# A change to a kernel

A Trainium2 kernel in Tile for eight cores. Each change is traced through the code before it is run; then its result is given, and at the end why.

## The inputs

From the reference program:

~~~python
D_MODEL = 2048
BATCH = 1
SEQ = 256
DEPTH = 2
GRID_W = 64
CTX_LEN = 256
HEAD_DIM = 128
GDN_HEADS = 8
NA_HEADS = 8
GDN_WIDTH = GDN_HEADS * HEAD_DIM
NA_WIDTH = NA_HEADS * HEAD_DIM
GDN_CONV = 5
GDN_CHUNK = 64
NA_KH = 8
NA_KW = 16
SC_CONV = 3
FFN_HIDDEN = -(-8 * D_MODEL // (3 * 256)) * 256
ROPE_THETA = 10000.0
NORM_EPS = 1e-6
EVEN_SEGS = (GDN_WIDTH, GDN_WIDTH, NA_WIDTH, NA_WIDTH, 2 * GDN_HEADS, 2 * GDN_HEADS, GDN_WIDTH, NA_WIDTH, GDN_WIDTH)
N_CTX_SEGS = 6
kernel_name = 'hybrid_gdn_natten_shortconv_dit'
_drawn_inputs = setup_float32
def setup_float32(seed: int = 0) -> dict:
    key = jax.random.key(0)
    ks = iter(jax.random.split(key, 32))
    n_even, n_odd = (DEPTH + 1) // 2, DEPTH // 2
    f32 = jnp.float32
    d = D_MODEL
    def normal(shape, scale):
        return jax.random.normal(next(ks), shape, f32) * scale
    def gain(shape):
        return 1.0 + normal(shape, 0.02)
    dt = jnp.exp(jax.random.uniform(next(ks), (n_even, 2, GDN_HEADS), f32,
                                    minval=math.log(1e-3), maxval=math.log(1e-1)))
    a_log = jnp.log(jax.random.uniform(next(ks), (n_even, 2, GDN_HEADS), f32, minval=1.0, maxval=16.0))
    mix_w = GDN_WIDTH + NA_WIDTH
    return {
        'x': normal((BATCH, SEQ, d), 1.0),
        'c': normal((BATCH, d), 1.0),
        'ctx': normal((BATCH, CTX_LEN, d), 1.0),
        'c_ctx': normal((d,), 1.0),
        'ada_w': normal((DEPTH, d, 6 * d), 0.5 * d ** -0.5),
        'ada_b': normal((DEPTH, 6 * d), 0.02),
        'norm_mix': gain((DEPTH, d)),
        'norm_ffn': gain((DEPTH, d)),
        'ffn_w_gate': normal((DEPTH, d, FFN_HIDDEN), d ** -0.5),
        'ffn_w_up': normal((DEPTH, d, FFN_HIDDEN), d ** -0.5),
        'ffn_w_down': normal((DEPTH, FFN_HIDDEN, d), FFN_HIDDEN ** -0.5),
        'final_norm': gain((d,)),
        'ev_w_in': normal((n_even, d, sum(EVEN_SEGS)), d ** -0.5),
        'ev_conv': normal((n_even, GDN_CONV, 3 * GDN_WIDTH), GDN_CONV ** -0.5),
        'ev_a_log': a_log,
        'ev_dt_bias': dt + jnp.log(-jnp.expm1(-dt)),
        'ev_gdn_norm': gain((n_even, HEAD_DIM)),
        'ev_rpb': normal((n_even, NA_HEADS, 2 * NA_KH - 1, 2 * NA_KW - 1), 0.1),
        'ev_w_out': normal((n_even, mix_w, d), mix_w ** -0.5),
        'od_w_in': normal((n_odd, d, 3 * d), d ** -0.5),
        'od_conv': normal((n_odd, SC_CONV, d), SC_CONV ** -0.5),
        'od_w_out': normal((n_odd, d, d), d ** -0.5),
    }
def setup_float32(seed=0):
    import zlib
    import numpy as np
    out = dict(_drawn_inputs(seed))
    spreads = {}
    factors = {'norm_mix': 4.565,
     'norm_ffn': 7.271,
     'final_norm': 2.784,
     'ev_gdn_norm': 8.0,
     'ev_rpb': 8.0}
    for name, (base, spread) in spreads.items():
        noise = np.random.default_rng([zlib.crc32(name.encode()), seed]).standard_normal(out[name].shape)
        drawn = base * np.exp(spread * noise) if base else spread * noise
        out[name] = jnp.asarray(drawn.astype(out[name].dtype))
    for name, factor in factors.items():
        out[name] = (out[name] * factor).astype(out[name].dtype)
    return out
def setup_inputs():
    return {k: jnp.asarray(v).astype(jnp.bfloat16) for k, v in setup_float32(0).items()}
~~~

## The kernel

This version passes the check below. Parts that the changes do not touch are left out, as marked.

~~~python
import math
import numpy as np
import concourse.bass as bass
from concourse import mybir
bf = mybir.dt.bfloat16
f32 = mybir.dt.float32
i32 = mybir.dt.int32
AF = mybir.ActivationFunctionType
ALU = mybir.AluOpType
AX = mybir.AxisListType
ALL = ("core_a", "core_b", "hbm")
G8 = [list(range(8))]
P = 128
D = 2048
EPS = 1e-6
# ... lines 16 to 35 left out
def _constants():
# ... lines 37 to 43 left out
    c["lev"] = _bf16(np.concatenate(lev, axis=1))
# ... lines 45 to 47 left out
    ang = np.concatenate([(t // 64)[:, None] * inv, (t % 64)[:, None] * inv], axis=-1).astype(np.float32)
# ... lines 49 to 53 left out
    c["rope_b"] = _bf16(np.concatenate([np.concatenate([cos, cos], 0), np.concatenate([sin, sin], 0), rot], axis=1))
# ... lines 55 to 59 left out
class Chains:
# ... lines 61 to 64 left out
    def run(self):
        while self.cs:
# ... lines 67 to 75 left out
            (r, _), c = best
# ... lines 77 to 92 left out
def kernel(tc, ins, outs):
    nc = tc.nc
    ins = {k: v[:] for k, v in ins.items()}
    V, S, T, GP, SP = nc.vector, nc.scalar, nc.tensor, nc.gpsimd, nc.sync
# ... lines 97 to 102 left out
    from contextlib import ExitStack
    with ExitStack() as es:
        pc = es.enter_context(tc.sbuf_pool(name="pc", bufs=1))
        pw = es.enter_context(tc.sbuf_pool(name="pw", bufs=1))
        pg_stack = ExitStack()
        pt = pg_stack.enter_context(tc.sbuf_pool(name="pt", bufs=2))
        pd = pg_stack.enter_context(tc.sbuf_pool(name="pd", bufs=1))
        pp = es.enter_context(tc.psum_pool(name="pp", bufs=1))
        loads = []
        depth = [4]
        after = []
# ... lines 114 to 122 left out
        def mm_ps(name="mm"):
            return pp.tile([P, 512], f32, name=name, tag="mm", bufs=3)
        def g_ps(name="g", dt=f32):
            return pp.tile([P, 512 if dt == f32 else 1024], dt, name=name, tag="gg", bufs=3)
        def l_ps(name="l", dt=f32):
            return pp.tile([P, 512 if dt == f32 else 1024], dt, name=name, tag="lv", bufs=2)
        NB = dict(G=11, F=8, D=6)
        SHP = dict(G=[P, 2048], F=[P, 4 * 704], D=[P, D])
        hist = {k: [] for k in NB}
        pend = []
        class Ld:
            def __init__(self, tag, name, src, n=None, rows=P, width=None):
                self.tag, self.name, self.src, self.n, self.rows, self.width = tag, name, src, n, rows, width
                self.t, self.ret = None, False
                pend.append(self)
            def emit(self):
                t = pw.tile(SHP[self.tag], bf, name=self.name, tag=self.tag, bufs=NB[self.tag])
                hist[self.tag].append(self)
                self.t = t[:] if self.n is None else t[:].rearrange("p (k n) -> p k n", n=self.n)
                if self.src is None:
                    return
                if self.rows < P:
                    GP.memset(self.t[self.rows:P, :], 0.0)
                    load(self.t[0:self.rows], self.src)
                elif self.tag == "F":
                    for i in range(2):
                        load(self.t[:, 2 * i:2 * i + 2], self.src[:, 2 * i:2 * i + 2])
                else:
                    load(self.t, self.src)
# ... lines 152 to 179 left out
        for T_ in (2, 3, 0, 1):
            src = (xin, cin)[T_ // 2]
            xtok[T_] = Ld("G", f"tok{T_}", src[(T_ % 2) * P:(T_ % 2) * P + P, :])
# ... lines 183 to 185 left out
        def load_ada(l, s):
            return [Ld("G", f"ada{l}{s}{h}", aw[l].rearrange("(k p) n -> p k n", p=P)[:, h * 8:h * 8 + 8, bass.ds(pid * 256 + s * D, 256)], n=256) for h in range(2)]
        def wk(lds, kt):
            return lds[kt // 8].t[:, kt % 8, :]
        def load_cols256(name, src):
            return [Ld("G", f"{name}{h}", src[:, h * 8:h * 8 + 8], n=256) for h in range(2)]
        def load_gate_up(l):
            return {(nm, h): Ld("F", f"{nm}{l}{h}", ins["ffn_w_" + nm][l].rearrange("(k p) n -> p k n", p=P)[:, h * 4:h * 4 + 4, :], n=704)
                    for h in range(4) for nm in ("gate", "up")}
        def load_down(l):
            return [Ld("D", f"down{l}{j}", ins["ffn_w_down"][l, j * P:j * P + (P if j < 5 else 64), :], rows=P if j < 5 else 64) for j in range(6)]
# ... lines 197 to 208 left out
        ones_f = pc.tile([P, P], f32, name="ones_f")
        GP.memset(ones_f[:], 1.0)
        zer_f = pd.tile([P, P], f32, name="zer_f")
        GP.memset(zer_f[:], 0.0)
        tri = pc.tile([P, 3 * P], f32, name="tri")
        triU, triL, identf = tri[:, 0:P], tri[:, P:2 * P], tri[:, 2 * P:3 * P]
# ... lines 215 to 220 stand in the diff
        GP.affine_select(out=flip[:, 0:64], in_=ones_f[:, 0:64], pattern=[[1, 64]], compare_op=ALU.is_equal, fill=0.0, base=-63, channel_multiplier=1)
        GP.affine_select(out=flip[:, 64:P], in_=ones_f[:, 64:P], pattern=[[1, 64]], compare_op=ALU.is_equal, fill=0.0, base=64 - 191, channel_multiplier=1)
        negm = pd.tile([P, 2, P], f32, name="negm")
        for d in range(2):
            GP.affine_select(out=negm[:, d, :], in_=zer_f[:], pattern=[[1 - 2 * d, P]], compare_op=ALU.is_ge, fill=-1e30, base=-1, channel_multiplier=2 * d - 1)
        ones_b = pc.tile([P, 2], bf, name="ones_b")
        V.memset(ones_b[:], 1.0)
        h_t = [Ld("D", f"h{i}", None, n=512) for i in range(4)]
        xr_t = [Ld("F", f"xr{i}", None) for i in range(8)]
# ... lines 230 to 234 left out
        SEG = dict(ka=0, va=1024, kb=2048, vb=3072, qa=4128, qb=5152, za=6176)
        wseg = {}
        def load_seg(sg):
            wseg[sg] = Ld("G", "w_" + sg, wi[:, :, bass.ds(pid * P + SEG[sg], P)], n=P)
# ... lines 239 to 248 left out
        def na_bias():
# ... lines 250 to 256 left out
            GP.tensor_tensor(out=biasm[:], in0=biasm[:], in1=namask[:].unsqueeze(1).to_broadcast([P, 2, 256]), op=ALU.add)
# ... lines 258 to 266 left out
        load_seg("qa")
        load_seg("kb")
        Fn(na_bias)
        for sg in ("vb", "qb", "za"):
            load_seg(sg)
        Fn(lambda: SP.dma_start(out=xown[:], in_=xin.rearrange("(t p) n -> p t n", p=P)[:, :, bass.ds(pid * 256, 256)]))
# ... lines 273 to 279 stand in the diff
        hold_b = Hold()
        down0 = load_down(0)
        wada1.update({s: load_ada(1, s) for s in (4, 3, 5)})
        odw = ins["od_w_in"][0].rearrange("(k p) n -> p k n", p=P)
        wod = {s: load_cols256(f"od{s}", odw[:, :, bass.ds(pid * 256 + s * D, 256)]) for s in (1, 2, 0)}
        wodo = load_cols256("odo", ins["od_w_out"][0].rearrange("(k p) n -> p k n", p=P))
        gu1 = load_gate_up(1)
# ... lines 287 to 321 stand in the diff
        V.memset(wz[:], 0.0)
        def warm(n, lhsT, rhs):
            wps = g_ps("warm")
            for _ in range(n):
                T.matmul(wps[:, 0:rhs.shape[-1]], lhsT=lhsT, rhs=rhs, start=True, stop=True)
        warm(28, wz[:, 0:P], wz[:])
        ps = g_ps("vt_ps", bf)
        T.transpose(ps[:, 0:P], vrow[:], ident[:])
        vt = pc.tile([P, 87], f32, name="vt")
        V.tensor_copy(out=vt[:], in_=ps[:, 0:87])
        wz2 = pd.tile([P, 512], bf, name="wz2")
        V.tensor_scalar(out=wz2[:], in0=wz[:], scalar1=vt[:, 0:1], scalar2=None, op0=ALU.mult)
        warm(9, wz2[:, 0:P], wz2[:])
        csf = pd.tile([P, 2, 16], f32, name="csf")
        cs = pc.tile([P, 4, 16], bf, name="cs")
        S.activation(out=csf[:].rearrange("p a b -> p (a b)"), in_=vt[:, 0:32], func=AF.Silu)
        V.tensor_copy(out=cs[:, 0:2, :], in_=csf[:])
        V.tensor_tensor(out=cs[:, 2:4, :], in0=csf[:], in1=cs[:, 0:2, :], op=ALU.subtract)
# ... lines 340 to 342 left out
        def ada_mm(w, ps_ap, rhs):
            for q in range(2):
                for kt in range(16):
                    mv = T.matmul(ps_ap[:, q, :], lhsT=wk(w, kt)[:, q * P:(q + 1) * P], rhs=rhs(kt), start=kt == 0, stop=kt == 15)
# ... lines 347 to 350 left out
        ada_mm(wsc1, psc_, lambda kt: cs[:, :, kt])
        ada_end = ada_mm(wsh1, psh_, lambda kt: cs[:, :, kt])
        e4 = pd.tile([P, 2, 4], f32, name="e4")
        for k, (ps_, s) in enumerate(((psc_, 1), (psh_, 0))):
            V.tensor_reduce(out=e4[:, :, k * 2:k * 2 + 2], in_=ps_.rearrange("p q (h v) -> p q v h", h=2), axis=AX.X, op=ALU.add)
# ... lines 356 to 364 left out
        dgr = {}
        def xr(kt):
            return xr_t[kt // 2].t.bitcast(f32)[:, (kt % 2) * 512:(kt % 2) * 512 + 512]
        junk = h_t[0].t.rearrange("p a b -> p (a b)")
        diag = {}
        for pair in ((2, 3), (0, 1)):
            sa = pd.tile([P, 2, 2], f32, name=f"ssq{pair[0]}")
            for i, T_ in enumerate(pair):
                src = xtok[T_].t
                S.activation(out=junk[:, 0:1152], in_=src[:, 0:1152], func=AF.Square, accum_out=sa[:, i, 0:1])
# ... lines 375 to 387 stand in the diff
            hi, lo = diag[T_]
            for b in range(4):
                ps = (g_ps, l_ps)[b % 2]("hT")
                for k4 in range(4):
                    kt = b * 4 + k4
                    for i, dd in enumerate((hi, lo)):
                        mv = T.matmul(ps[:, k4 * P:(k4 + 1) * P], lhsT=src[:, kt * P:(kt + 1) * P], rhs=dd[:], start=i == 0, stop=i == 1)
                        if T_ == 1:
                            behind(mv, ada_end)
                for k2 in range(2):
                    kt = b * 4 + k2 * 2
                    dst = xr_t[kt // 2].t.bitcast(f32)[:, 0:1024].rearrange("p (k n) -> p k n", n=512)[:, :, T_ * P:(T_ + 1) * P]
# ... lines 400 to 404 left out
        dg = pd.tile([P, 15, P], bf, name="dg")
        for j in range(15):
            GP.tensor_scalar(out=dg[:, j, :], in0=ident[:], scalar1=vt[:, 66 + j:67 + j], scalar2=None, op0=ALU.mult)
        retire(list(xtok.values()))
        def hx(kt, a=0, b=512):
            return h_t[kt // 4].t[:, kt % 4, a:b]
        for kt in range(16):
            for vi in range(2):
                c0 = (kt % 2) * 4 + vi
                sc, sh = eall[:, kt // 2, c0:c0 + 1], eall[:, kt // 2, c0 + 2:c0 + 3]
                o, i_ = hx(kt, vi * 256, vi * 256 + 256), xr(kt)[:, vi * 256:vi * 256 + 256]
                if kt % 5 == 3 and vi == 0:
                    GP.tensor_scalar(out=o, in0=i_, scalar1=sc, scalar2=sh, op0=ALU.mult, op1=ALU.add)
                elif kt % 5 in (1, 4) and kt < 15:
# ... lines 419 to 424 left out
        for k, n in (("ka", 2), ("va", 2), ("qa", 1)):
            pads[k] = pd.tile([P, n, 260], bf, name="pad_" + k)
            GP.memset(pads[k][:, :, 0:2], 0.0)
            GP.memset(pads[k][:, :, 258:260], 0.0)
        qbT = pd.tile([P, 256], bf, name="qbT")
        kbT = pd.tile([P, 512], bf, name="kbT")
        vbT = pd.tile([P, 512], bf, name="vbT")
        zb = pd.tile([P, 256], bf, name="zb")
        def proj_chain():
            arr = dict(ka=27.0, va=30.0, qa=33.0, kb=36.0, vb=40.0, qb=43.0, za=46.0)
            for sg in ("ka", "va", "qa", "kb", "vb", "qb", "za"):
                yield arr[sg]
                n = 512 if sg in ("ka", "va", "kb", "vb") else 256
# ... lines 438 to 445 stand in the diff
                    S.copy(out=kbT[:], in_=ps[:])
                elif sg == "vb":
                    S.copy(out=vbT[:], in_=ps[:])
                elif sg == "qb":
                    S.activation(out=qbT[:], in_=ps[:, 0:256], func=AF.Copy, scale=128 ** -0.5)
                else:
                    zth = pt.tile([P, 256], bf, name="zth", bufs=1)
                    S.activation(out=zth[:], in_=ps[:, 0:256], func=AF.Tanh, scale=0.5)
# ... lines 454 to 460 stand in the diff
        beta = pd.tile([P, 4, 2], f32, name="beta")
        nbeta = pd.tile([P, 4, 2], f32, name="nbeta")
        g8 = pd.tile([P, 4, 2], f32, name="g8")
        gc = pd.tile([P, 16], f32, name="gc")
# ... lines 465 to 470 left out
        idb4 = ident[:].unsqueeze(1).to_broadcast([P, 4, P])
        def gate_chain():
            pab = l_ps("pab")[:, 0:128].rearrange("p (g n) -> p g n", n=32)
            for g in range(4):
                for kt in range(16):
                    T.matmul(pab[:, g, :], lhsT=hx(kt, g * P, g * P + P), rhs=wab_t[:, kt, :], start=kt == 0, stop=kt == 15)
# ... lines 477 to 488 left out
            pgc = g_ps("pgc")
# ... lines 490 to 492 left out
            T.matmul(pgc[:, 8:16], lhsT=ones_f[:], rhs=g8[:].rearrange("p t d -> p (t d)"), start=True, stop=True)
            V.tensor_copy(out=gc[:], in_=pgc[:, 0:16])
            gdif = pd.tile([P, 8], f32, name="gdif")
            V.tensor_tensor(out=gdif[:], in0=gc[:, 8:16], in1=gc[:, 0:8], op=ALU.subtract)
# ... lines 497 to 500 left out
            for gi in (1, 0):
                pg = g_ps("pg")
# ... lines 503 to 506 left out
                df = pt.tile([P, 512], f32, name="df", bufs=2)
                for j in range(4):
                    n = gi * 4 + j
                    V.scalar_tensor_tensor(out=df[:, j * P:(j + 1) * P], in0=pg[:, j * P:(j + 1) * P], scalar=gc[:, n:n + 1],
                                           in1=negm[:, n % 2, :], op0=ALU.subtract, op1=ALU.min)
                S.activation(out=Es[gi][:].rearrange("p a b -> p (a b)"), in_=df[:], func=AF.Exp)
                if gi == 0:
                    S.activation(out=eq[:].rearrange("p a b -> p (a b)"), in_=pg[:], func=AF.Exp)
                    GP.tensor_tensor(out=Ei[:], in0=Es[0][:], in1=idb4, op=ALU.add)
                yield (1.0, 1.8, f"E{gi}")
        def gather(pairs, a2a=()):
            both = list(pairs) + list(a2a)
            with tc.collective(replica_groups=G8, shared_outs=[o for o, _ in both], sems=len(both)) as cc:
                inc = []
                for k, (o, i) in enumerate(both):
                    if k < len(pairs):
                        inc.append(cc.remote_dma_broadcast_einops(o, i, remote_sem=cc.sems[k], repeat="R p f -> S p R f"))
                    else:
                        inc.append(cc.remote_dma_broadcast_einops(o, i, remote_sem=cc.sems[k], rearrange="R p S f -> S p R f"))
                for k, (o, _) in enumerate(both):
                    cc.wait_inc(cc.sems[k], inc[k], acquire=[o])
        def conv_mm(sg):
            si = ("ka", "va", "qa").index(sg)
            n = 512 if sg != "qa" else 256
            py = g_ps("py")
            for tap in range(5):
                T.matmul(py[:, 0:n], lhsT=dg[:, tap * 3 + si, :], rhs=pads[sg][:, :, tap:tap + 256], start=tap == 0, stop=tap == 4)
            return py
        def conv_step(sg):
            n = 512 if sg != "qa" else 256
            py = conv_mm(sg)
            th = pt.tile([P, 512], f32, name="th", bufs=1)
# ... lines 539 to 542 left out
        def normed(sg, name, post, res):
            yield ["p_" + sg]
            n = 512 if sg != "qa" else 256
            nt = n // P
            s2 = conv_step(sg)
            sq = pt.tile([P, 512], bf, name="sq", bufs=1)
            S.activation(out=sq[:, 0:n], in_=s2[:], func=AF.Square)
            yield (n * 0.0026, 2.0)
            pn = g_ps("pn")
# ... lines 552 to 560 stand in the diff
                V.tensor_scalar(out=dgt[:], in0=identf, scalar1=rk[:, j:j + 1], scalar2=post, op0=ALU.mult, op1=ALU.mult)
                dgs.append(dgt)
            a1 = pt.tile([P, 256], bf, name="rp1", bufs=1)
            a2 = pt.tile([P, 256], bf, name="rp2", bufs=1)
            V.tensor_tensor(out=a2[:], in0=pn[:, 0:256], in1=sinb, op=ALU.mult)
            V.tensor_tensor(out=a1[:], in0=s2[:, 0:256], in1=cosb, op=ALU.mult)
            V.tensor_tensor(out=a1[:], in0=a1[:], in1=a2[:], op=ALU.add)
            yield (0.25, 2.8, "n2_" + sg)
            pb = g_ps("bc")
            for j in range(nt):
                T.matmul(pb[:, j * P:(j + 1) * P], lhsT=ones_f[:], rhs=dgs[j][:], start=True, stop=True)
            o = pd.tile([P, n], bf, name=name)
            V.tensor_tensor(out=o[:, 0:256], in0=a1[:], in1=pb[:, 0:256], op=ALU.mult)
            if n > 256:
                V.tensor_tensor(out=o[:, 256:n], in0=s2[:, 256:n], in1=pb[:, 256:n], op=ALU.mult)
            res[name] = o
            yield (0.25 * nt, 0.9)
        kT, NT = {}, {}
        k_tok, Kg, kd, v_tok, u, wT = {}, {}, {}, {}, {}, {}
        def nts(gi, lv):
            o = pd.tile([P, 4, P], bf, name="nts", tag=f"nts{gi}", bufs=2)
            (V if lv < 2 else GP).tensor_tensor(out=o[:].rearrange("p (t d) n -> p t (d n)", d=2), in0=NT[gi][:].rearrange("p (t d) n -> p t (d n)", d=2),
                             in1=lev[:, lv, :].unsqueeze(1).to_broadcast([P, 2, 256]), op=ALU.mult)
            return o
        def xtile(gi, nm):
            return pd.tile([P, 4, P], bf, name=nm, tag=f"{nm}{gi}", bufs=2)
        kr = pd.tile([P, 512], bf, name="kr")
        kkp = {}
        rho = pd.tile([P, 4], f32, name="rho")
        rinv = pd.tile([P, 4], f32, name="rinv")
        vk = pd.tile([P, 4], f32, name="vk")
# ... lines 592 to 595 left out
        def kk_of(gi):
            ps = g_ps(f"kk{gi}")
# ... lines 598 to 602 left out
            for t in range(2):
                T.transpose(pk[:, 512 + t * P:512 + (t + 1) * P], kr[:, gi * 256 + t * P:gi * 256 + (t + 1) * P], ident[:])
            k_tok[gi] = pd.tile([P, 2, P], bf, name=f"ktok{gi}")
            S.copy(out=k_tok[gi][:].rearrange("p a b -> p (a b)"), in_=pk[:, 512:768])
        def kn_chain():
            yield ["p_ka"]
            py = conv_mm("ka")
            th = pt.tile([P, 512], f32, name="th", bufs=1)
            sq = pt.tile([P, 512], bf, name="sq", bufs=1)
# ... lines 612 to 619 left out
            pn = g_ps("pn")
            for t in (2, 3, 0, 1):
                T.matmul(pn[:, 256 + t:257 + t], lhsT=sq[:, t * P:(t + 1) * P], rhs=ones_b[:, 0:1], start=True, stop=True)
            T.matmul(pn[:, 0:256], lhsT=rotm, rhs=sx_[:], start=True, stop=True)
            V.tensor_scalar(out=vk[:], in0=pn[:, 256:260], scalar1=4.0 * EPS, scalar2=None, op0=ALU.add)
            rc = pt.tile([P, 4], f32, name="rc")
            V.reciprocal(out=rc[:], in_=vk[:])
            V.tensor_tensor(out=nbr2[:], in0=nbeta[:], in1=rc[:].unsqueeze(2).to_broadcast([P, 4, 2]), op=ALU.mult)
            a1 = pt.tile([P, 256], bf, name="rp1", bufs=1)
            a2 = pt.tile([P, 256], bf, name="rp2", bufs=1)
            V.tensor_tensor(out=a2[:], in0=pn[:, 0:256], in1=sinb, op=ALU.mult)
            GP.tensor_tensor(out=a1[:], in0=sx_[:], in1=cosb, op=ALU.mult)
            V.tensor_tensor(out=kr[:, 0:256], in0=a1[:], in1=a2[:], op=ALU.add)
            yield (0.25, 0.9, "n2")
            yield (0.0, 0.4)
# ... lines 635 to 642 stand in the diff
            V.tensor_scalar(out=nbr[:], in0=br[:], scalar1=-1.0, scalar2=None, op0=ALU.mult)
            V.tensor_tensor(out=ekr[:].rearrange("p (t d) -> p t d", d=2), in0=ekd[:].rearrange("p (t d) -> p t d", d=2), in1=rb2, op=ALU.mult)
            yield (0.0, 2.0, "rho")
        def k_chain(gi):
# ... lines 647 to 654 left out
            pN = g_ps("pN", bf)
            for j in range(4):
                T.transpose(pN[:, j * P:(j + 1) * P], n0[:, j, :], ident[:])
            X, XT = xtile(gi, "X"), xtile(gi, "XT")
            V.tensor_tensor(out=XT[:], in0=n0[:], in1=idb4, op=ALU.add)
            V.tensor_tensor(out=X[:], in0=pN[:, 0:512].rearrange("p (j n) -> p j n", n=P), in1=idb4, op=ALU.add)
# ... lines 661 to 664 left out
            for lv in range(1, 7):
                py = l_ps("py")
                for j in range(4):
                    T.matmul(py[:, j * P:(j + 1) * P], lhsT=Ns[:, j, :], rhs=X[:, j, :], start=True, stop=True)
                Y = pt.tile([P, 4, P], bf, name="Y", bufs=3)
# ... lines 670 to 675 left out
                    if lv > 1:
                        behind(kg_, xt_last)
                if lv in (5, 6):
                    for jj in (lv * 2 - 10, lv * 2 - 9):
# ... lines 680 to 686 stand in the diff
                    for j in range(4):
                        T.matmul(pz[:, j * P:(j + 1) * P], lhsT=XT[:, j, :], rhs=Y[:, j, :], start=True, stop=True)
                    S.copy(out=Xn[:].rearrange("p a b -> p (a b)"), in_=pz[:])
                pzt = l_ps("pzt")
                for j in range(4):
# ... lines 692 to 698 stand in the diff
                T.matmul(pw_[:, j * P:(j + 1) * P], lhsT=Kg[gi][:, j, :], rhs=XT[:, j, :], start=True, stop=True)
            wT[gi] = pd.tile([P, 4, P], bf, name=f"wT{gi}")
            S.copy(out=wT[gi][:].rearrange("p a b -> p (a b)"), in_=pw_[:])
            pu = l_ps("pu")
# ... lines 703 to 708 left out
        def v_chain():
# ... lines 710 to 712 left out
            yield ["rho"]
            pv = g_ps("pv", bf)
            for T_ in range(4):
                T.transpose(pv[:, T_ * P:(T_ + 1) * P], s2[:, T_ * P:(T_ + 1) * P], ident[:])
            for gi in (1, 0):
                v_tok[gi] = pd.tile([P, 2, P], bf, name=f"vtok{gi}")
                for t in range(2):
                    S.activation(out=v_tok[gi][:, t, :], in_=pv[:, gi * 256 + t * P:gi * 256 + (t + 1) * P], func=AF.Copy, scale=rinv[:, gi * 2 + t:gi * 2 + t + 1])
            yield (0.3, 0.6, "v0", "v1")
        qd = pd.tile([P, 4, P], bf, name="qd")
# ... lines 723 to 729 stand in the diff
                             in1=qT[:].rearrange("p (t n) -> p t n", n=P).unsqueeze(2).to_broadcast([P, 2, 2, P]), op=ALU.mult)
            pkq = g_ps("pkq")
            for t in range(2):
                T.matmul(pkq[:, t * P:(t + 1) * P], lhsT=kr[:, t * P:(t + 1) * P], rhs=qT[:, t * P:(t + 1) * P], start=True, stop=True)
            for t in range(2):
                V.scalar_tensor_tensor(out=AT[:, t * 2:t * 2 + 2, :], in0=Ei[:, t * 2:t * 2 + 2, :], scalar=rho[:, t:t + 1],
                                       in1=pkq[:, t * P:(t + 1) * P].unsqueeze(1).to_broadcast([P, 2, P]), op0=ALU.mult, op1=ALU.mult)
            yield (0.15, 1.0, "q")
        gz = pd.tile([P, 2, P], f32, name="gz")
        def z_chain():
            yield ["p_za"]
# ... lines 741 to 747 stand in the diff
        def na_chain():
            vb_tok = pd.tile([P, 4, P], bf, name="vb_tok")
            pT = pd.tile([P, 4, 256], bf, name="pT")
            yield ["p_vb"]
            pv = g_ps("pvb", bf)
            for t in range(4):
                T.transpose(pv[:, t * P:(t + 1) * P], vbT[:, t * P:(t + 1) * P], ident[:])
# ... lines 755 to 758 left out
            for qt in range(2):
                ps = g_ps("sc")
                T.matmul(ps[:], lhsT=qbT[:, qt * P:(qt + 1) * P], rhs=kbT[:], start=True, stop=False)
                T.matmul(ps[:, 0:256], lhsT=flip[:], rhs=biasm[:, qt, :], start=False, stop=True)
                nmx = pt.tile([P, 1], f32, name="nmx")
                V.tensor_reduce(out=nmx[:], in_=ps[:], axis=AX.X, op=ALU.max, negate=True)
                pr_ = pt.tile([P, 512], bf, name="prob")
                sm = pt.tile([P, 1], f32, name="smx")
# ... lines 767 to 772 left out
            for qt in range(2):
                pt_ = g_ps("ppT", bf)
                for kt in range(4):
                    T.transpose(pt_[:, kt * P:(kt + 1) * P], prs[qt][:, kt * P:(kt + 1) * P], ident[:])
# ... lines 777 to 779 left out
            po = g_ps("po")
            for kt in range(4):
                T.matmul(po[:, 0:256], lhsT=vb_tok[:, kt, :], rhs=pT[:, kt, :], start=kt == 0, stop=kt == 3)
            S.copy(out=yna[:], in_=po[:, 0:256])
            gather([(ya_t[0].t, yna[:])])
            yield (0.5, 0.5, "na")
        ygd = pd.tile([P, 256], bf, name="ygd")
        def scan_chain():
            Sf, Sb = {}, {}
            vns, Sbs = {}, {}
            yield ["u1"]
            for step in range(4):
# ... lines 792 to 794 left out
                for d in range(2):
                    t = (step % 2) if d == 0 else 1 - (step % 2)
                    j = t * 2 + d
                    vn = pd.tile([P, P], bf, name=f"vn{d}{step}")
                    vns[d, step] = vn
                    if step == 0:
                        S.copy(out=vn[:], in_=u[gi][:, j, :])
                    else:
                        pv = g_ps("pvn")
                        T.matmul(pv[:, 0:P], lhsT=wT[gi][:, j, :], rhs=Sb[d][:], start=True, stop=True)
                        V.scalar_tensor_tensor(out=vn[:], in0=pv[:, 0:P], scalar=nbr[:, gi * 2 + t, d:d + 1], in1=u[gi][:, j, :], op0=ALU.mult, op1=ALU.add)
# ... lines 806 to 808 left out
                for d in range(2):
# ... lines 810 to 812 left out
                    pS = g_ps("pS")
                    T.matmul(pS[:, 0:P], lhsT=kd[gi][:, j, :], rhs=vns[d, step][:], start=True, stop=True)
                    sb = pd.tile([P, P], bf, name=f"Sb{d}{step}")
                    sf = pt.tile([P, P], f32, name=f"Sf{d}")
# ... lines 817 to 827 left out
            vo = pt.tile([P, 2], f32, name="vo")
            oP = []
            for t in range(2):
                o_ = g_ps("oP")
# ... lines 832 to 835 left out
                    T.matmul(o_[:, 0:P], lhsT=qd[:, j, :], rhs=Sbs[d, step - 1][:], start=k == 0, stop=False)
                for k, d in enumerate((0, 1) if t == 0 else (1, 0)):
                    step = 2 + (t if d == 0 else 1 - t)
                    j = t * 2 + d
# ... lines 840 to 848 stand in the diff
            py = l_ps("pyT", bf)
            for t in range(2):
                T.transpose(py[:, t * P:(t + 1) * P], yt[:, t, :], ident[:])
            V.tensor_copy(out=ygd[:], in_=py[:, 0:256])
            yield (0.7, 2.0)
        ada_res = {l: pc.tile([P, 12], f32, name=f"ada_v{l}") for l in range(2)}
        def ada_seg(l, s, w):
            ps = g_ps("adar")
            pv = ps[:, 0:4].rearrange("p (q v) -> p q v", v=2)
            ada_mm(w, pv, lambda kt: cs[:, 0:3:2, kt])
            res = ada_res[l][:, s * 2:s * 2 + 2]
            V.tensor_reduce(out=res, in_=pv, axis=AX.X, op=ALU.add)
            V.tensor_tensor(out=res, in0=res, in1=adab_ap(l, s), op=ALU.add)
            retire(w)
            return res
        ada0 = {}
        xT = pc.tile([P, 2, 2, P], bf, name="xT")
        def ada_chain():
            yield 52.0
            ps = g_ps("xT_ps", bf)
            for q in range(2):
# ... lines 870 to 879 stand in the diff
        ch.add(2, k_chain(1))
        ch.add(3, k_chain(0))
        ch.add(4, v_chain())
        ch.add(0, scan_chain())
        ch.add(6, q_chain())
        ch.add(8, z_chain())
        ch.add(7, na_chain())
        ch.add(11, ada_chain())
        ch.run()
        def scale_vec(sc, norm_col, name):
# ... lines 890 to 898 stand in the diff
        flip5 = [0]
        def ps5(name):
            flip5[0] += 1
            return mm_ps(name) if flip5[0] % 5 < 3 else l_ps(name)
        def prescale(xprev, g, s_, name):
# ... lines 904 to 906 left out
            for t in range(2):
                o = pf.tile([P, 2, P], f32, name=f"sx{t}", tag=f"sx{t}", bufs=2)
                for q in range(2):
                    GP.tensor_scalar(out=o[:, q, :], in0=xprev(t)[:, q, :], scalar1=s_[:, q:q + 1], scalar2=None, op0=ALU.mult)
                sx.append(o)
            return sg, sx
        def residual(t, ps_q, g, xprev, name, pre, sh):
            sg, sx = pre
            xs = pf.tile([P, 2, XP], bf, name=f"xs{t}", tag="xs", bufs=2)
# ... lines 916 to 924 left out
        def out_proj(wt, parts, g, xprev, name, pre, sh, then, hold=None):
            ps = {(t, q): ps5("op") for t in range(2) for q in range(2)}
            res = []
            for k, (ya, ktf) in enumerate(parts):
                for t in range(2):
                    for q in range(2):
                        for r in range(8):
                            mm = T.matmul(ps[t, q][:, 0:P], lhsT=wk(wt, ktf(r))[:, q * P:(q + 1) * P], rhs=ya[:, r, t * P:(t + 1) * P],
# ... lines 933 to 935 left out
                    if k == len(parts) - 1:
                        x_, xs = residual(t, [ps[t, q][:, 0:P] for q in range(2)], g, xprev(t), f"{name}{t}", pre, sh)
                        res.append(x_)
                        then(t, x_, xs)
            return res
        nrm = {}
        def norm_gather(t, xc, xs, name, defer=False):
            sq = pf.tile([P, 2, P], bf, name="sqx", tag="sqx", bufs=2)
            S.activation(out=sq[:].rearrange("p a b -> p (a b)"), in_=xc[:].rearrange("p a b -> p (a b)"), func=AF.Square)
            ps = g_ps("pst")
            for q in range(2):
                T.matmul(ps[:, 0:1], lhsT=sq[:, q, :], rhs=ones_b[:, 0:1], start=q == 0, stop=q == 1)
            st = pf.tile([P, 1], f32, name="stx", tag="stx", bufs=2)
            V.tensor_copy(out=st[:], in_=ps[:, 0:1])
            h = pf.tile([P, 8, 2 * XP], bf, name="h_" + name, tag="hall", bufs=2)
            sa = pf.tile([P, 8, 1], f32, name="sa", tag="sa", bufs=2)
# ... lines 952 to 955 left out
            gather(prs)
        def row_scale(name, t, hold=None):
            h, sa, _ = nrm[name, t]
            v = pf.tile([P, 1], f32, name="rsv", tag="rsv", bufs=2)
# ... lines 960 to 967 stand in the diff
            T.matmul(ps[:, 0:P], lhsT=ones_f[:], rhs=dgt[:], start=True, stop=True)
            rb = pf.tile([P, P], f32, name="rb", tag="rb", bufs=2)
            V.tensor_copy(out=rb[:], in_=ps[:, 0:P])
            nrm[name, t][2] = rb
        def hk(name, t, kt, n=P + 1):
            return nrm[name, t][0][:, kt // 2, (kt % 2) * XP:(kt % 2) * XP + n]
        pre = prescale(lambda t: xT[:, t], ada0[2], sF0[:], "x1")
        x1 = out_proj(wout, [(ya_t[0].t, lambda r: 8 + r), (ya_t[1].t, lambda r: r)], ada0[2], lambda t: xT[:, t], "x1", pre, ada0[3],
                      lambda t, x_, xs: norm_gather(t, x_, xs, "f0"), hold_a)
        retire(wout + ya_t)
        ada0[5] = ada_seg(0, 5, wada0[5])
        ada1 = {}
        for s in (1, 0):
            ada1[s] = ada_seg(1, s, wada1[s])
        def ffn(l, gu, down, hn, g2, xprev, name, s_, sh, then, between=None, hold=None):
            pre = prescale(xprev, g2, s_, name)
            act = pf.tile([P, 2, 6, P], bf, name="act", tag="act", bufs=1)
            GP.memset(act[64:P, :, 5, :], 0.0)
            for t in range(2):
                row_scale(hn, t, hold if t == 0 else None)
                for m in range(6):
# ... lines 989 to 991 left out
                    for i, nm in enumerate(("gate", "up")):
                        for kt in range(16):
                            T.matmul(pv[0:n, i, 0:P + 1], lhsT=gu[nm, kt // 4].t[:, kt % 4, m * P:m * P + n], rhs=hk(hn, t, kt), start=kt == 0, stop=kt == 15)
                    rb = nrm[hn, t][2]
                    tgu = pt.tile([P, 2, P], f32, name="tgu")
                    bi = pt.tile([P, 1], f32, name="bi")
# ... lines 998 to 1005 left out
            def collect(t):
                ps = ps5("rs")
                for r in range(8):
                    rr[t, "mm"] = T.matmul(ps[:, 0:256], lhsT=ident[:], rhs=rr[t][:, r, :], start=r == 0, stop=r == 7)
                x_, xs = residual(t, [ps[:, q * P:(q + 1) * P] for q in range(2)], g2, xprev(t), f"{name}{t}", pre, sh)
                return x_, then(t, x_, xs)
            res = []
            held = []
            for t in range(2):
                ri = pf.tile([P, 8, 256], bf, name=f"ri{t}", tag="ri", bufs=2)
                for sdst in range(8):
# ... lines 1017 to 1026 left out
                    if t == 1 and sdst == 3:
                        x_, held = collect(0)
                        res.append(x_)
                ro = pf.tile([P, 8, 256], bf, name=f"ro{t}", tag="ro", bufs=2)
                gather(held, [(ro[:], ri[:])])
                rr[t] = ro
            retire(down)
            warm(8, ri[:, 7, 0:P], ri[:, 7, :])
            def last():
                x_, held = collect(1)
                gather(held)
                res.append(x_)
                return rr[1, "mm"]
            return res, last
        sM1 = scale_vec(ada1[1], 58, "sM1")
        def ada_late(s):
            def f():
                ada1[s] = ada_seg(1, s, wada1[s])
            return f
        x2, x2_last = ffn(0, gu0, down0, "f0", ada0[5], lambda t: x1[t], "x2", sM1[:], ada1[0], lambda t, x_, xs: norm_gather(t, x_, xs, "m1", True),
# ... lines 1047 to 1052 left out
        for q in range(2):
            GP.memset(pr[q][:, 0:1], 0.0)
            GP.memset(pr[q][:, 257:258], 0.0)
        acc = [pf.tile([P, 256], f32, name=f"od_a{q}") for q in range(2)]
        for t in range(2):
            row_scale("m1", t)
            for q in range(2):
# ... lines 1060 to 1062 left out
                for i, s in enumerate((1, 2)):
                    for kt in range(16):
                        mv = T.matmul(pv[:, i, 0:P + 1], lhsT=wk(wod[s], kt)[:, q * P:(q + 1) * P], rhs=hk("m1", t, kt), start=kt == 0, stop=kt == 15)
# ... lines 1066 to 1068 left out
                for kt in range(16):
                    T.matmul(psb[:, 0:P + 1], lhsT=wk(wod[0], kt)[:, q * P:(q + 1) * P], rhs=hk("m1", t, kt), start=kt == 0, stop=kt == 15)
                rb = nrm["m1", t][2]
                tm = pt.tile([P, 2, P], f32, name="od_t")
# ... lines 1073 to 1083 left out
                if t == 1:
                    gather([(ya2[q][:], yo[q][:])])
# ... lines 1086 to 1094 left out
        ot = [pf.tile([P, D], bf, name=f"ot{t}") for t in range(2)]
        eps_t = pf.tile([P, 1], f32, name="eps_t")
        GP.memset(eps_t[:], EPS)
        def finish(t):
            fa = nrm["fin", t][0]
            rf = pf.tile([P, 1], f32, name=f"rf{t}")
            V.tensor_reduce(out=rf[:], in_=nrm["fin", t][1][:].rearrange("p r n -> p n r"), axis=AX.X, op=ALU.add)
            S.activation(out=rf[:], in_=rf[:], func=AF.Sqrt, scale=1.0 / D, bias=eps_t[:])
            V.reciprocal(out=rf[:], in_=rf[:])
            for hh in range(2):
                ps = g_ps("fT", bf)
                for j in range(8):
                    r, q = (hh * 8 + j) // 2, j % 2
                    T.transpose(ps[:, j * P:(j + 1) * P], fa[:, r, q * XP:q * XP + P], ident[:])
# ... lines 1109 to 1119 left out
~~~

## The check

Each version is built for the chip and then run in the instruction-level simulator with its race detector on. The run must end, and the outputs must be finite and agree with the reference within bounds. A version can fail by a data race, a semaphore race, a deadlock, NaN or inf, wrong values, a read of memory that it has not written, or a refusal by the build. The simulator fills memory that was never written with NaN and refuses most reads of bytes that still belong to an earlier tile. Tile gives a tile its slot at its first write; tiles of one tag take their slots in the order in which the code first writes them, while other ready work may be reordered; a deadlock over slots is found when the kernel is built. The race detector takes semaphore waits and drains, with what follows from them, as order. Queue order serves between TensorE's matmuls and transposes, except in the row-tile case below; on another engine it does not order a compute instruction's write after an earlier compute instruction's read, whatever the distance. It also counts as data races, when nothing orders them, two engines on one PSUM bank and 32-partition quadrant, reads included; two matmuls from different row tiles of one tiling mode into one bank and quadrant; and two Pool instructions in which different Q7 cores both read or both write the same 16 partitions, the cores being counted from each operand's start partition. A wait on an engine's compute instruction covers its earlier compute instructions. Most reads of SBUF or PSUM bytes last written under another tensor's name are refused, padding included.

## Change 1, to the kernel above

~~~diff
--- before.py
+++ after.py
@@ -215,6 +215,8 @@
         GP.affine_select(out=identf, in_=ones_f[:], pattern=[[1, P]], compare_op=ALU.is_equal, fill=0.0, base=0, channel_multiplier=-1)
         ident = pc.tile([P, P], bf, name="ident")
         V.tensor_copy(out=ident[:], in_=identf)
+        identn = pd.tile([P, P], f32, name="identn")
+        GP.tensor_scalar(out=identn[:], in0=identf, scalar1=math.sqrt(D), scalar2=None, op0=ALU.mult)
         GP.affine_select(out=triU, in_=ones_f[:], pattern=[[1, P]], compare_op=ALU.is_ge, fill=0.0, base=0, channel_multiplier=-1)
         GP.affine_select(out=triL, in_=ones_f[:], pattern=[[-1, P]], compare_op=ALU.is_ge, fill=0.0, base=0, channel_multiplier=1)
         flip = pd.tile([P, P], bf, name="flip")
@@ -273,7 +275,7 @@
         gu0 = load_gate_up(0)
         wada0 = {s: load_ada(0, s) for s in (2, 4, 3, 5)}
         wout = load_cols256("wo", ins["ev_w_out"][0].rearrange("(k p) n -> p k n", p=P))
-        ya_t = [Ld("G", f"ya{i}", None, n=256) for i in range(2)]
+        ya_t = [Ld("D", f"ya{i}", None, n=256) for i in range(2)]
         wada1 = {s: load_ada(1, s) for s in (1, 0)}
         hold_a = Hold()
         wada1[2] = load_ada(1, 2)
@@ -287,35 +289,22 @@
         hold_d = Hold()
         down1 = load_down(1)
         pump()
-        def rsqrt(v, n, name):
-            y = pt.tile([P, n], f32, name="rs_y_" + name)
-            a = pt.tile([P, n], f32, name="rs_a_" + name)
-            V.tensor_scalar(out=a[:].bitcast(i32), in0=v.bitcast(i32), scalar1=1, scalar2=None, op0=ALU.logical_shift_right)
+        def rsqrt_pool(v, n, name, add):
+            y = pt.tile([P, n], f32, name="rp_y_" + name)
+            GP.tensor_scalar(out=y[:], in0=v, scalar1=add, scalar2=-0.5, op0=ALU.add, op1=ALU.pow)
+            return y
+        def rsqrt(v, name, mul, add):
+            y = pt.tile([P, 1], f32, name="rs_y_" + name)
+            a = pt.tile([P, 1], f32, name="rs_a_" + name)
+            w = pt.tile([P, 1], f32, name="rs_w_" + name)
+            V.tensor_scalar(out=w[:], in0=v, scalar1=mul, scalar2=add, op0=ALU.mult, op1=ALU.add)
+            V.tensor_scalar(out=a[:].bitcast(i32), in0=w[:].bitcast(i32), scalar1=1, scalar2=None, op0=ALU.logical_shift_right)
             V.tensor_scalar(out=y[:].bitcast(i32), in0=a[:].bitcast(i32), scalar1=-1, scalar2=1597463007, op0=ALU.mult, op1=ALU.add)
-            if n == 1:
-                w = pt.tile([P, 1], f32, name="rs_w_" + name)
-                V.tensor_scalar(out=w[:], in0=v, scalar1=-0.5, scalar2=None, op0=ALU.mult)
-                for _ in range(2):
-                    V.scalar_tensor_tensor(out=a[:], in0=y[:], scalar=w[:, 0:1], in1=y[:], op0=ALU.mult, op1=ALU.mult)
-                    V.scalar_tensor_tensor(out=y[:], in0=a[:], scalar=1.5, in1=y[:], op0=ALU.add, op1=ALU.mult)
-                return y
+            V.tensor_scalar(out=w[:], in0=w[:], scalar1=-0.5, scalar2=None, op0=ALU.mult)
             for _ in range(2):
-                V.scalar_tensor_tensor(out=a[:], in0=y[:], scalar=-0.5, in1=y[:], op0=ALU.mult, op1=ALU.mult)
-                V.tensor_tensor(out=a[:], in0=a[:], in1=v, op=ALU.mult)
+                V.scalar_tensor_tensor(out=a[:], in0=y[:], scalar=w[:, 0:1], in1=y[:], op0=ALU.mult, op1=ALU.mult)
                 V.scalar_tensor_tensor(out=y[:], in0=a[:], scalar=1.5, in1=y[:], op0=ALU.add, op1=ALU.mult)
             return y
-        def bcast_rows(r, n):
-            ps = g_ps("bc")
-            for j in range(n):
-                dg = pt.tile([P, P], f32, name="dgr", bufs=2)
-                V.tensor_scalar(out=dg[:], in0=identf, scalar1=r[:, j:j + 1], scalar2=None, op0=ALU.mult)
-                T.matmul(ps[:, j * P:(j + 1) * P], lhsT=ones_f[:], rhs=dg[:], start=True, stop=True)
-            return ps
-        def row_stats_to_r(st_all, n, name):
-            v = pt.tile([P, n], f32, name="st_" + name)
-            V.tensor_reduce(out=v[:], in_=st_all[:].rearrange("p r n -> p n r"), axis=AX.X, op=ALU.add)
-            V.tensor_scalar(out=v[:], in0=v[:], scalar1=1.0 / D, scalar2=EPS, op0=ALU.mult, op1=ALU.add)
-            return rsqrt(v[:], n, name)
         def hk(h, kt, c0, c1):
             return h[:, kt // 2, (kt % 2) * XP + c0:(kt % 2) * XP + c1]
         wz = pd.tile([P, 512], bf, name="wz")
@@ -375,13 +364,12 @@
                 V.scalar_tensor_tensor(out=junk[:, 1152:2048], in0=src[:, 1152:2048], scalar=1.0, in1=src[:, 1152:2048], op0=ALU.mult, op1=ALU.mult, accum_out=sa[:, i, 1:2])
             v = pt.tile([P, 2], f32, name="ssv")
             V.tensor_tensor(out=v[:], in0=sa[:, :, 0], in1=sa[:, :, 1], op=ALU.add)
-            V.tensor_scalar(out=v[:], in0=v[:], scalar1=1.0 / D, scalar2=EPS, op0=ALU.mult, op1=ALU.add)
-            r = rsqrt(v[:], 2, "s")
+            r = rsqrt_pool(v[:], 2, "s", D * EPS)
             for i, T_ in enumerate(pair):
                 hi = pd.tile([P, P], bf, name=f"dhi{T_}")
                 lo = pd.tile([P, P], bf, name=f"dlo{T_}")
-                V.tensor_scalar(out=hi[:], in0=ident[:], scalar1=r[:, i:i + 1], scalar2=None, op0=ALU.mult)
-                V.scalar_tensor_tensor(out=lo[:], in0=ident[:], scalar=r[:, i:i + 1], in1=hi[:], op0=ALU.mult, op1=ALU.subtract)
+                V.tensor_scalar(out=hi[:], in0=identn[:], scalar1=r[:, i:i + 1], scalar2=None, op0=ALU.mult)
+                V.scalar_tensor_tensor(out=lo[:], in0=identn[:], scalar=r[:, i:i + 1], in1=hi[:], op0=ALU.mult, op1=ALU.subtract)
                 diag[T_] = (hi, lo)
         for T_ in (2, 3, 0, 1):
             src = xtok[T_].t
@@ -438,8 +426,8 @@
                 ps = mm_ps("pj")
                 for kt in range(16):
                     T.matmul(ps[:, 0:n], lhsT=wseg[sg].t[:, kt, :], rhs=hx(kt, 0, n), start=kt == 0, stop=kt == 15)
-                    if kt % 4 == 3 and kt < 15:
-                        yield (n * 0.00206, 0.0)
+                    if kt % 2 == 1 and kt < 15:
+                        yield (n * 0.00103, 0.0)
                 if sg in pads:
                     S.copy(out=pads[sg][:, :, 2:258], in_=ps[:, 0:n].rearrange("p (a n) -> p a n", n=256))
                 elif sg == "kb":
@@ -454,7 +442,7 @@
                     V.scalar_tensor_tensor(out=zb[:], in0=zth[:], scalar=1.0, in1=ps[:, 0:256], op0=ALU.add, op1=ALU.mult)
                 retire([wseg[sg]])
                 ch.done["p_" + sg] = ch.t + 1.5
-                yield (n * 0.00206, 0.0)
+                yield (n * 0.00103, 0.0)
             retire(h_t)
         gt = {}
         pidv = V.partition_id()
@@ -552,9 +540,9 @@
             for t in range(nt):
                 T.matmul(pn[:, 256 + t:257 + t], lhsT=sq[:, t * P:(t + 1) * P], rhs=ones_b[:, 0:1], start=True, stop=True)
             T.matmul(pn[:, 0:256], lhsT=rotm, rhs=s2[:, 0:256], start=True, stop=True)
-            v = pt.tile([P, nt], f32, name=f"vn{nt}")
-            V.tensor_scalar(out=v[:], in0=pn[:, 256:256 + nt], scalar1=0.25, scalar2=EPS, op0=ALU.mult, op1=ALU.add)
-            rk = rsqrt(v[:], nt, f"n{nt}")
+            vn = pt.tile([P, nt], f32, name=f"vn{nt}")
+            V.tensor_copy(out=vn[:], in_=pn[:, 256:256 + nt])
+            rk = rsqrt_pool(vn[:], nt, f"n{nt}", 4.0 * EPS)
             dgs = []
             for j in range(nt):
                 dgt = pt.tile([P, P], f32, name="dgr", bufs=4)
@@ -635,8 +623,7 @@
             kk_of(0)
             yield (0.3, 0.4, "kT")
             yield (0.0, 2.0)
-            r = rsqrt(vk[:], 4, "k")
-            V.tensor_copy(out=rho[:], in_=r[:])
+            GP.tensor_scalar(out=rho[:], in0=vk[:], scalar1=-0.5, scalar2=None, op0=ALU.pow)
             V.scalar_tensor_tensor(out=rinv[:], in0=vk[:], scalar=0.5, in1=rho[:], op0=ALU.mult, op1=ALU.mult)
             rb2 = rho[:].unsqueeze(2).to_broadcast([P, 4, 2])
             V.tensor_tensor(out=br[:], in0=beta[:], in1=rb2, op=ALU.mult)
@@ -680,7 +667,7 @@
                         m_ = gi * 4 + jj
                         kd_ = V.tensor_scalar(out=kd[gi][:, jj, :], in0=k_tok[gi][:, jj // 2, :], scalar1=ekr[:, m_:m_ + 1], scalar2=None, op0=ALU.mult)
                         behind(kd_, y_last)
-                yield (0.3, 0.9)
+                yield (0.27, 0.75)
                 Xn, XTn = xtile(gi, "X"), xtile(gi, "XT")
                 if lv < 6:
                     pz = mm_ps("pz")
@@ -692,7 +679,7 @@
                     T.matmul(pzt[:, j * P:(j + 1) * P], lhsT=Y[:, j, :], rhs=XT[:, j, :], start=True, stop=True)
                 xt_last = S.copy(out=XTn[:].rearrange("p a b -> p (a b)"), in_=pzt[:])
                 X, XT = Xn, XTn
-                yield (0.55, 1.0)
+                yield (0.53, 0.65)
             yield [f"v{gi}"]
             pw_ = l_ps("pw")
             for j in range(4):
@@ -723,7 +710,7 @@
         AT = pd.tile([P, 4, P], bf, name="AT")
         def q_chain():
             res = {}
-            yield from normed("qa", "qT", 0.5 * 128 ** -0.5, res)
+            yield from normed("qa", "qT", 128 ** -0.5, res)
             qT = res["qT"]
             yield ["E0", "kT", "rho"]
             GP.tensor_tensor(out=qd[:].rearrange("p (t d) n -> p t d n", d=2), in0=eq[:].rearrange("p (t d) n -> p t d n", d=2),
@@ -741,7 +728,7 @@
             pz_ = g_ps("pzz", bf)
             for t in range(2):
                 T.transpose(pz_[:, t * P:(t + 1) * P], zb[:, t * P:(t + 1) * P], ident[:])
-            V.scalar_tensor_tensor(out=gz[:], in0=pz_[:, 0:256].rearrange("p (t n) -> p t n", n=P), scalar=0.5,
+            V.scalar_tensor_tensor(out=gz[:], in0=pz_[:, 0:256].rearrange("p (t n) -> p t n", n=P), scalar=0.5 * math.sqrt(P),
                                    in1=gn[:].unsqueeze(1).to_broadcast([P, 2, P]), op0=ALU.mult, op1=ALU.mult)
             yield (0.15, 0.6, "z")
         yna = pd.tile([P, 256], bf, name="yna")
@@ -840,9 +827,8 @@
                     T.matmul(o_[:, 0:P], lhsT=AT[:, j, :], rhs=vns[d, step][:], start=False, stop=k == 1)
                 jk = l_ps("jk")
                 S.activation(out=jk[:, 0:P], in_=o_[:, 0:P], func=AF.Square, accum_out=vo[:, t:t + 1])
-            warm(7, vns[0, 3][:], kbT[:])
-            V.tensor_scalar(out=vo[:], in0=vo[:], scalar1=1.0 / P, scalar2=EPS, op0=ALU.mult, op1=ALU.add)
-            ro = rsqrt(vo[:], 2, "o")
+            yield (0.9, 0.0)
+            ro = rsqrt_pool(vo[:], 2, "o", P * EPS)
             yt = pt.tile([P, 2, P], bf, name="yt")
             for t in range(2):
                 V.scalar_tensor_tensor(out=yt[:, t, :], in0=oP[t][:, 0:P], scalar=ro[:, t:t + 1], in1=gz[:, t, :], op0=ALU.mult, op1=ALU.mult)
@@ -870,10 +856,6 @@
                 for t in range(2):
                     T.transpose(ps[:, t * 256 + q * P:t * 256 + (q + 1) * P], xown[:, t, q * P:(q + 1) * P], ident[:])
             S.copy(out=xT[:].rearrange("p a b c -> p (a b c)"), in_=ps[:, 0:512])
-            for s, at in ((2, 70.0), (4, 73.5), (3, 77.0)):
-                yield at
-                ada0[s] = ada_seg(0, s, wada0[s])
-                yield (0.9, 0.0)
         ch.add(9, gate_chain())
         ch.add(10, proj_chain())
         ch.add(1, kn_chain())
@@ -890,9 +872,11 @@
             s_ = pc.tile([P, 2], f32, name=name)
             V.scalar_tensor_tensor(out=s_[:], in0=sc, scalar=1.0, in1=vt[:, norm_col:norm_col + 2], op0=ALU.add, op1=ALU.mult)
             return s_
+        gather([(ya_t[1].t, ygd[:])])
+        for s in (2, 4, 3):
+            ada0[s] = ada_seg(0, s, wada0[s])
+        warm(8, ygd[:, 0:P], ygd[:])
         sF0 = scale_vec(ada0[4], 60, "sF0")
-        gather([(ya_t[1].t, ygd[:])])
-        warm(12, ygd[:, 0:P], ygd[:])
         pg_stack.close()
         pt = es.enter_context(tc.sbuf_pool(name="pt2", bufs=2, reuse_waits="tile"))
         pf = es.enter_context(tc.sbuf_pool(name="pf", bufs=1, reuse_waits="tile"))
@@ -960,8 +944,7 @@
             first = V.tensor_reduce(out=v[:], in_=sa[:].rearrange("p r n -> p n r"), axis=AX.X, op=ALU.add)
             if hold is not None:
                 release(hold, first)
-            V.tensor_scalar(out=v[:], in0=v[:], scalar1=1.0 / D, scalar2=EPS, op0=ALU.mult, op1=ALU.add)
-            r_ = rsqrt(v[:], 1, "m")
+            r_ = rsqrt(v[:], "m", 1.0 / D, EPS)
             dgt = pf.tile([P, P], f32, name="dgt", tag="dgt", bufs=1)
             V.tensor_scalar(out=dgt[:], in0=identf, scalar1=r_[:, 0:1], scalar2=None, op0=ALU.mult)
             ps = g_ps("bc")
~~~

### Trace

1. The hunks in order.
 - (a) New `identn` in `pd`, `[P, P]` f32 (512 B per partition), written by `GP`.
 - (b) `ya_t` moves from tag `G` (11 slots) to tag `D` (6 slots).
 - (c) `rsqrt` is rewritten for one column; `rsqrt_pool` uses `add`, `pow` on Pool; `bcast_rows` and `row_stats_to_r` go.
 - (d) Token norms use `D * EPS` and `identn`.
 - (e) `proj_chain` yields every 2 `kt`.
 - (f) `normed` copies `pn` to SBUF, then uses Pool; the qT `post` changes.
 - (g) `rho` is written by Pool `pow`.
 - (h) `k_chain` yield costs change.
 - (i) `gz` gains `math.sqrt(P)`; the scan drops `warm(7, ...)`, adds a yield and uses `rsqrt_pool`.
 - (j) `ada_seg(0, s)` for 2, 4, 3 leaves `ada_chain` and follows the second gather; the last `warm` goes from 12 to 8.
 - (k) `row_scale` calls the new `rsqrt`.

2. `identn`: `identf` is a slice of `tri`, filled by the `affine_select` two statements earlier on the same engine over the same 128 partitions. `GP.tensor_scalar(out=identn[:], in0=identf, ...)` starts at partition 0, so each Q7 core reads the 16 partitions it wrote itself, and Tile orders the pair. The readers are `hi` and `lo` on Vector. The tile stays f32, so sqrt(2048) = 45.25 is not rounded to bf16. Space: 512 B are added in `pd`, while `rs_y_`/`rs_a_` tags for "s", "n2", "k", "o" leave `pt`. Growth is small, and the total cannot be formed.

3. Does the tag move break a shape? `SHP["D"]` is `[P, 2048]`, as is `SHP["G"]`; `n=256` gives `[P, 8, 256]` in both. `ya[:, r, t*P:(t+1)*P]` stays in bounds, and the gather writes all 8 blocks.

4. Can six `D` slots deadlock? The `D` loads in `pend` order are h0 to h3, ya0, ya1, down0_0 to down0_5, later down1. The first six fill the count exactly: h0..h3 = 4, ya0 and ya1 = 6. The seventh, down0_0, needs h0 gone; down0_1 to down0_3 need h1 to h3, which `retire(h_t)` closes at the end of `proj_chain`. down0_4 and down0_5 need ya0 and ya1, retired by `retire(wout + ya_t)` straight after `x1 = out_proj(...)`. The first use of `down` is inside `ffn(0, ...)`, later in the code. `Hold` and `pump` are not printed, but a strictly ordered pump blocked at down0_4 would hold back only what follows: down0_5, wada1 (4, 3, 5), `wod`, `wodo`, `gu1`, down1. None of these has a printed use before that retire. `wada1[1]`, `wada1[0]` and `wada1[2]` stand ahead of down0.

5. The same by slot, since a tile gets its slot at first write. If down0_0..3 are written before the gathers, they take the two untouched slots and two h slots. ya0 and ya1 then take the other two h slots. Live tiles never exceed six: 4 down0 + 2 ya. If the gathers come first, ya0 and ya1 take free slots. No order asks for a seventh live tile.

6. Could a peer write ya0 while this core still reads an h tile in that slot? `shared_outs=[o ...]` hands the destination to the collective, and `ya` shared recycled `G` slots before as well. The slot's release depends on all accessors of h. The internals of the ready signal are not printed; the printed declaration names the tile to Tile, so a race does not follow from the lines.

7. `G` pressure with `wada0` retired later. wada0 (2, 4, 3, 5) is 8 tiles, wout 2: 10 of 11, plus one tile of `wada1[1]`. The second tile of `wada1[1]` needs an `ada0` retire, now after `ch.run()`. Its reader `ada_seg(1, s, ...)` follows `out_proj`, so `.t` exists by then. At `ada_seg(0, 2, ...)` the earlier `tok` and segment tiles of `G` are retired by `retire(list(xtok.values()))` and `retire([wseg[sg]])`. The ya tiles no longer occupy `G`, which eases it.

8. Does anything read `ada0` before its new place? `sF0` reads `ada0[4]` and now follows the loop; `prescale(... ada0[2] ...)` and `ada0[3]` come later. `ada_seg` uses `pc` and `gg` tiles only, and stands before `pg_stack.close()`. `ygd` in `pd` is read by gather and `warm`, both before the close.

9. Algebra of the token norm: old r = (v/D + EPS)^-0.5 = sqrt(D)·(v + D·EPS)^-0.5. New r has the second factor and `identn` the first. Equal.

10. Query: old rk = (0.25·pn + EPS)^-0.5 with post 0.5·128^-0.5. New rk = (pn + 4·EPS)^-0.5 is half the old one, with post doubled. The products agree. Pool may not touch PSUM; `V.tensor_copy(out=vn[:], in_=pn[:, 256:256 + nt])` supplies SBUF. `rho` = vk^-0.5, where `vk` already holds pn + 4·EPS in SBUF: unchanged in value.

11. Output norm: (vo/P + EPS)^-0.5 = sqrt(P)·(vo + P·EPS)^-0.5, and `gz` carries `0.5 * math.sqrt(P)`. `yt` multiplies `ro` and `gz` once. `vo` is an SBUF accumulator output. All bases are a sum of squares plus a positive term, so `pow` gives no NaN.

12. Is `pow` legal as `op1` on Pool? The Trainium skill does not say. The operands are f32 `[P, n]` in SBUF with immediates, a form that breaks no stated limit.

13. New `rsqrt`: w = v/D + EPS; a = w bits shifted; y = magic − a; then w = −0.5·w in place after its last bit read; two Newton steps a = y·w·y, y = (a + 1.5)·y. This matches the removed n == 1 branch. Tile waits between these Vector instructions. Printed callers use the new signature; no printed line calls the removed helpers.

14. Does the added scan yield strand PSUM? Two `oP` tiles now live in `gg` (3 slots) while other chains run on the third. Printed users such as `ppT`, `po`, `pn`, `bc`, `xT_ps` fill and drain their tile without a yield in between. The tails of the `sc` loop are left out; the printed `prob` and `prs` names point to a drain in each trip. `jk` and `pyT` use tag `lv`. One remaining slot is slow but moves on.

15. Projection yields: 7·0.00103n + 0.00103n = 8·0.00103n, the old 4·0.00206n. `ps` was held across yields before, in `mm` with 3 slots; `pz` is copied out within one step.

16. Weighing: no fault follows. The riskiest new access is the remote write into `ya` in a `D` slot beside down0, closed by `retire(h_t)` and by `retire(wout + ya_t)` ahead of `ffn`. The unstated `pow` on Pool and the unprinted `pump` leave some doubt. The forecast is a pass.

Verdict before the run: it passes the check (chance of passing: 82 in 100).

### Result

The version was refused by the build.

~~~text
AssertionError: tensor_scalar on nc.gpsimd: op0=add and op1=pow must each be one of bypass, add, subtract, mult, max, min, is_equal, is_gt, is_ge, is_le, is_lt, the Pool engine's TENSOR_SCALAR op set (neuron-cc: NCC_IXCG966 "Instruction engine check failed (Pool)"; a bit-vector op pair is a Vector-engine-only form there, NCC_IBIR766). not_equal and the bit-vector ops run on nc.vector.tensor_scalar; divide, pow, mod and abs_max on neither engine's tensor_scalar
~~~

## Trying a fix

The build refuses a `tensor_scalar` on `nc.gpsimd` with `op0=add` and `op1=pow`. That pair stands only in `rsqrt_pool`, added by the change, whose first printed call is the token norm's `rsqrt_pool(v[:], 2, "s", D * EPS)`. Step 12 raised the form and let it pass. The query and output norms share the helper, and the `rho` line has `op0=ALU.pow`, which the same list excludes. The message bars `pow` from the Vector engine's `tensor_scalar` too, so moving the line would not help. One repair supplies v + add to the power -0.5 without `pow`. The shift cannot run on Pool, so Vector makes the integer seed, and Pool runs the Newton steps with multiply and add. Mending the helper and sending `rho` through it cures all four uses and keeps the folded factors.

~~~diff
--- before.py
+++ after.py
@@ -290,7 +290,17 @@
         down1 = load_down(1)
         pump()
-        def rsqrt_pool(v, n, name, add):
-            y = pt.tile([P, n], f32, name="rp_y_" + name)
-            GP.tensor_scalar(out=y[:], in0=v, scalar1=add, scalar2=-0.5, op0=ALU.add, op1=ALU.pow)
+        def rsqrt_pool(v, n, name, add, y=None):
+            if y is None:
+                y = pt.tile([P, n], f32, name="rp_y_" + name)
+            a = pt.tile([P, n], f32, name="rp_a_" + name)
+            if add:
+                V.tensor_scalar(out=v, in0=v, scalar1=add, scalar2=None, op0=ALU.add)
+            V.tensor_scalar(out=a[:].bitcast(i32), in0=v.bitcast(i32), scalar1=1, scalar2=None, op0=ALU.logical_shift_right)
+            V.tensor_scalar(out=y[:].bitcast(i32), in0=a[:].bitcast(i32), scalar1=-1, scalar2=1597463007, op0=ALU.mult, op1=ALU.add)
+            for _ in range(2):
+                GP.tensor_tensor(out=a[:], in0=y[:], in1=y[:], op=ALU.mult)
+                GP.tensor_tensor(out=a[:], in0=a[:], in1=v, op=ALU.mult)
+                GP.tensor_scalar(out=a[:], in0=a[:], scalar1=-0.5, scalar2=1.5, op0=ALU.mult, op1=ALU.add)
+                GP.tensor_tensor(out=y[:], in0=y[:], in1=a[:], op=ALU.mult)
             return y
         def rsqrt(v, name, mul, add):
@@ -624,5 +634,5 @@
             yield (0.3, 0.4, "kT")
             yield (0.0, 2.0)
-            GP.tensor_scalar(out=rho[:], in0=vk[:], scalar1=-0.5, scalar2=None, op0=ALU.pow)
+            rsqrt_pool(vk[:], 4, "k", 0.0, rho)
             V.scalar_tensor_tensor(out=rinv[:], in0=vk[:], scalar=0.5, in1=rho[:], op0=ALU.mult, op1=ALU.mult)
             rb2 = rho[:].unsqueeze(2).to_broadcast([P, 4, 2])
~~~

No `pow` remains, and every Pool operation left in the helper is add or multiply. Two Newton steps from the same seed are what the passing kernel used. `vk` stays untouched for `rinv`, while `v`, `vn` and `vo` have no later printed reader after the in-place add. The `a` tiles bring back space that the old helper held, so `identn` remains the main growth. The `ya` tiles in `D` were never built; with the unprinted `pump` they are the chief hidden risk. Chance of passing: 82 in 100.

The patched version passed the check.

The run confirms that the shared helper and the `rho` line were the fault, and that `ya_t` in tag `D` passes; the patched version was not run on a chip. The patch cures the fault but gives up doing the inverse root on Pool alone: add, shift and seed stand on Vector. The forecast says `v`, `vn` and `vo` have "no later printed reader after the in-place add"; the helper's own shift and Newton lines read them. No run tested the other hunks alone.

## Why change 1 failed

The rule that decides is an engine and form rule: each operation of a Pool `tensor_scalar` has to come from that instruction's own set. It comes from the build's message; shapes, memories and values play no part. Before the change these lines were protected because the removed `rsqrt` built its roots on Vector from a shift, an integer seed and Newton steps, with no power operation.

On a chip. The build refuses this version, so no program exists and nothing reaches a chip.

The trace in hindsight. Step 12 went wrong. It asked the right question, "Is `pow` legal as `op1` on Pool?", then closed it with "a form that breaks no stated limit". The lack of a known limit was taken as permission, and dtype, shape and memory were checked in place of the operation. The printed code offered a warning: the visible `GP.tensor_scalar` calls in the passing kernel use only `ALU.mult` and `ALU.add`, and its printed inverse roots come from shifts and Newton steps on Vector or, in `finish`, from `AF.Sqrt` on `S` followed by `V.reciprocal`. That made `pow` a new operation for this engine and form. Step 16 mentioned the doubt but still forecast a pass.

Step 1 (j) is wrong to call the `warm` that goes from 12 to 8 the last: `warm(8, ri[:, 7, 0:P], ri[:, 7, :])` in `ffn` stands later. No conclusion rests on it. Step 2 miscounts: the `affine_select` that fills `identf` is not two statements earlier. A tile call, `V.tensor_copy` and another tile call lie between; it is the preceding printed Pool instruction. The conclusion is unaffected. Step 8 is wrong to say that `ada_seg` uses `pc` and `gg` tiles only: through `wk(w, kt)` it also reads the weight tiles in `pw`. That pool is entered on `es` and stays open past `pg_stack.close()`, so the conclusion stands.

The recounts in steps 4, 7, 10, 11 and 15 hold. The pass of the patched version agrees with steps 5, 6 and 14, but tests none of them separately.

To carry over. When a change moves arithmetic to Pool's `tensor_scalar`, check every `op0` and `op1` against that instruction's own op set; the message excludes `pow` there and on Vector's `tensor_scalar` as well.
